# A change to a kernel

A Trainium2 kernel in raw Bass. Each change is traced through the code before it is run; then its result is given, and at the end why.

## The inputs

From the reference program:

~~~python
D_MODEL = 1024
BATCH = 1
SEQ = 256
DEPTH = 2
GRID_W = 64
CTX_LEN = 256
N_MIXERS = 2
N_GDN_LAYERS = (DEPTH + 1) // 2
N_SWA_LAYERS = DEPTH // 2
GDN_HEADS = 8
GDN_DK = D_MODEL // GDN_HEADS
GDN_DV = GDN_DK
GDN_WIDTH = GDN_HEADS * GDN_DK
GDN_CONV = 5
GDN_CHUNK = 64
GDN_IN_WIDTH = 4 * GDN_WIDTH + 4 * GDN_HEADS
SWA_Q_HEADS = 16
SWA_KV_HEADS = 4
SWA_GROUP = SWA_Q_HEADS // SWA_KV_HEADS
SWA_HEAD_DIM = D_MODEL // SWA_Q_HEADS
SWA_Q_WIDTH = SWA_Q_HEADS * SWA_HEAD_DIM
SWA_KV_WIDTH = SWA_KV_HEADS * SWA_HEAD_DIM
WINDOW = 128
ATTN_BLOCK = 128
ROPE_BASE = 10000.0
ROPE_AXIS_DIM = SWA_HEAD_DIM // 2
PEER_HEADS = 8
N_KEYS = 128
N_EXPERTS = N_KEYS * N_KEYS
PEER_TOPK = 16
PEER_D_KEY = 256
PEER_HALF = PEER_D_KEY // 2
PEER_BLOCK = 128
ADA_CHUNKS = 6
RMS_EPS = 1e-6
NEG_INF = -1e30
F32 = jnp.float32
DEPTH_2 = 1
EPS = 1e-6
ROPE_THETA = 10000.0
NEG = -1e30
M_HEADS = 4
M_DQK = 64
M_DV = 128
M_CHUNK = 64
M_CONV = 4
M_QK = M_HEADS * M_DQK
M_V = M_HEADS * M_DV
def setup_inputs(seed=0):
    out = dict(first_inputs(seed))
    for name, value in second_inputs(seed + 1).items():
        if name != "x":
            out[name + "_2"] = value
    return out
def setup_inputs(seed=0):
    import zlib
    import numpy as np
    out = dict(_drawn_inputs(seed))
    spreads = {}
    factors = {'norm1_g': 3.672,
     'gdn_norm_g': 4.63,
     'swa_sinks': 64.0,
     'norm1_w_2': 4.556,
     'm_conv_b_2': 64.0,
     'm_igate_b_2': 64.0,
     'm_out_norm_w_2': 23.82,
     'q_norm_w_2': 8.0,
     'kcmp_norm_w_2': 41.208,
     'kslc_norm_w_2': 22.202,
     'kwin_norm_w_2': 8.0,
     'cmp_k_pe_2': 50.835,
     'cmp_v_pe_2': 36.863,
     'merge_gate_b_2': 22.861,
     'norm2_w_2': 11.156,
     'ffn_conv_b_2': 22.906}
    for name, (base, spread) in spreads.items():
        noise = np.random.default_rng([zlib.crc32(name.encode()), seed]).standard_normal(out[name].shape)
        drawn = base * np.exp(spread * noise) if base else spread * noise
        out[name] = jnp.asarray(drawn.astype(out[name].dtype))
    for name, factor in factors.items():
        out[name] = (out[name] * factor).astype(out[name].dtype)
    return out
~~~

## The kernel

This version passes the check below. Parts that the changes do not touch are left out, as marked.

~~~python
from contextlib import ExitStack
import numpy as np
import concourse.bass as bass
from concourse import mybir
F32 = mybir.dt.float32
F32R = mybir.dt.float32r
U32 = mybir.dt.uint32
BF16 = mybir.dt.bfloat16
ALU = mybir.AluOpType
ACT = mybir.ActivationFunctionType
AX = mybir.AxisListType
MUL, ADD, SUB, MAX = ALU.mult, ALU.add, ALU.subtract, ALU.max
# ... lines 13 to 21 stand in the diff
        self.value = 0
        self.after = {}
# ... lines 24 to 26 left out
    def then_inc(self, signal, event, by=1):
        signal.value += by
        signal.after[event] = signal.value
        if self.ins is not None:
            self.ins.then_inc(signal.handle, by)
# ... lines 32 to 36 left out
    def wait_ge(self, signal, event):
        if not self.real:
            return
        value = signal.after[event]
        if self.past.get(signal, 0) < value:
            self.e.wait_ge(signal.handle, value)
            self.past[signal] = value
# ... lines 44 to 47 left out
class Vec(Queue):
    def tt(self, out, a, b, op):
        return Op(self.e.tensor_tensor(out, a, b, op) if self.real else None)
    def ts(self, out, a, s1, s2, op0, op1=None):
# ... lines 52 to 60 left out
    def cp(self, out, a):
        return Op(self.e.tensor_copy(out, a) if self.real else None)
    def red(self, out, a, op):
        return Op(self.e.tensor_reduce(out, a, AX.X, op) if self.real else None)
    def rcp(self, out, a):
        return Op(self.e.reciprocal(out, a) if self.real else None)
    def set(self, out, v):
        return Op(self.e.memset(out, v) if self.real else None)
# ... lines 69 to 77 left out
    def act(self, out, a, func, bias=0.0, scale=1.0, acc=None):
        if not self.real:
            return Op(None)
        if acc is None:
            return Op(self.e.activation(out, a, func, bias=bias, scale=scale))
        return Op(self.e.activation(out, a, func, bias=bias, scale=scale, accum_out=acc))
    def cp(self, out, a, scale=1.0):
        return Op(self.e.activation(out, a, ACT.Copy, scale=scale) if self.real else None)
class Pe(Queue):
    def mm(self, out, l, r, start, stop, skip=False):
        return Op(self.e.matmul(out, l, r, start=start, stop=stop, skip_group_check=skip) if self.real else None)
    def tr(self, out, a, ident):
        return Op(self.e.transpose(out, a, ident) if self.real else None)
    def mm3(self, out, l, r, start, stop, skip=False):
        self.mm(out, l[0], r[0], start, False, skip=skip)
        self.mm(out, l[0], r[1], False, False, skip=skip)
        return self.mm(out, l[1], r[0], False, stop, skip=skip)
# ... lines 95 to 103 left out
def columns(widths):
    at, out = 0, {}
    for name, w in widths:
        out[name] = (at, w)
        at += w
    return out, at
SMALL, NSMALL = columns([
    ("adab0", 48), ("adab1", 48), ("n1g0", 8), ("n1g1", 8), ("n2g0", 8), ("n2g1", 8), ("cT", 16),
    ("convw", 120), ("alog", 16), ("dtb", 16), ("gng", 1), ("sinks", 16), ("fg", 8), ("n1w2", 8),
# ... lines 113 to 119 stand in the diff
NSAC, NNSAC = columns([("perm", 128), ("cos", 256), ("sin", 256), ("caus", 256), ("cadd", 30),
                       ("cmul", 30), ("triF", 128)])
def plan(d):
    out = []
    def add(name, n, lead=(), order=None, whole=False):
# ... lines 125 to 135 left out
    def ada(n, q):
        src = d["ada"][256 * q:256 * q + 256, 512 * n:512 * n + 512]
        out.append((("ada", n, q), src.rearrange("(c p) n -> p c n", p=128), 1024, True))
    for n in range(4):
        for q in range(4):
            ada(n, q)
    out.append((("gdn_ab",), d["gdn_ab"].rearrange("(c p) n -> p c n", p=128), 256, True))
# ... lines 143 to 149 stand in the diff
        add("u", 128, (l,))
        add("v", 128, (l,))
# ... lines 152 to 156 left out
    add("w_in2", 32)
# ... lines 158 to 167 left out
class Memory:
# ... lines 169 to 172 left out
        self.at = (nc.sbuf_base + 63) // 64 * 64
        self.made = {}
    def alloc(self, stack, name, shape, dt=F32):
        size = 4
        for n in shape[1:]:
            size *= n
        at = self.at
        self.at = (at + size + 31) // 32 * 32
        assert self.at <= self.top, (name, self.at)
        stack.callback(self.back, at)
        if name not in self.made:
            self.made[name] = self.nc.alloc_sbuf_tensor_at(name, list(shape), dt, offset=at)
        return self.made[name]
    def back(self, at):
        self.at = at
    def alloc_top(self, name, shape):
        self.top -= 4 * shape[1]
        if name not in self.made:
            self.made[name] = self.nc.alloc_sbuf_tensor_at(name, list(shape), F32, offset=self.top)
        return self.made[name]
# ... lines 193 to 209 left out
def program(nc, d):
    mem = Memory(nc)
    signals = Signals(nc)
    with ExitStack() as ctx:
        bank = [ctx.enter_context(nc.psum_tensor(f"ps{i}", [128, 512], F32)) for i in range(8)]
# ... lines 215 to 218 left out
def issue(nc, d, mem, S, bank, real, ctx):
# ... lines 220 to 224 left out
    alloc = mem.alloc
    def pair(st, name, shape):
        return alloc(st, name + "h", shape, F32R), alloc(st, name + "l", shape, F32R)
    def bc(ap, shape):
        return ap.broadcast_to(shape)
# ... lines 230 to 240 left out
    small = alloc(ctx, "small", [128, NSMALL])
    cst = alloc(ctx, "cst", [128, NCONST])
    mod = alloc(ctx, "mod", [128, 2, 48, 2])
    gsc = alloc(ctx, "gsc", [128, 2, 2, 8, 2])
    eps = alloc(ctx, "eps", [128, 4])
    hi = alloc(ctx, "hi", [128, AHEAD, 1024], F32R)
    lo = alloc(ctx, "lo", [128, AHEAD, 1024], F32R)
    def sm(name):
        a, w = SMALL[name]
        return small[:, a:a + w]
# ... lines 251 to 257 stand in the diff
    act.dma(XT[:, :, :], d["xT"]).then_inc(s_x, 0, 16)
    for j, value in enumerate((EPS, 128.0 * EPS, 1.0, 0.0)):
        dve.set(eps[:, j:j + 1], value).then_inc(s_eps, j)
# ... lines 261 to 265 left out
    at = {t[0]: i for i, t in enumerate(stream)}
    slots = [ring[:, i, :] for i in range(RING)]
    slots += [mem.alloc_top(f"ring{i}", [128, 1024])[:, :] for i in range(MORE)]
    arrived = [S(f"arrived{i}") for i in range(RING + MORE)]
    s_hi, s_lo_dve, s_lo_pool, s_used = S("hi_ready"), S("lo_ready_dve"), S("lo_ready_pool"), S("tile_used")
    def slot(i):
        return i % (RING + MORE) if i < DEEP else i % RING
    before, pair_of, pair_before = {}, {}, {}
# ... lines 274 to 276 left out
        before[i] = inside.get(slot(i))
# ... lines 278 to 288 left out
    def sync():
        for i, (_, src, w, _) in enumerate(stream):
            j = before[i]
            if j is not None:
                if j in release:
                    sp.wait_ge(*release[j])
                elif whole(j):
                    sp.wait_ge(s_used, j)
# ... lines 297 to 301 left out
            sp.dma(dst, src).then_inc(arrived[slot(i)], i, 16)
    release = {}
    split = {"hi": 0, "lo": 0}
    def hi_to(i):
        while split["hi"] < min(rank[i] + AHEAD, len(splits)):
            t = splits[split["hi"]]
            if t > i + REACH:
                break
            split["hi"] += 1
            k, w = pair_of[t], stream[t][2]
            act.wait_ge(arrived[slot(t)], t)
            if pair_before[t] is not None:
                act.wait_ge(s_used, pair_before[t])
            act.cp(hi[:, k, 0:w], slots[slot(t)][:, 0:w]).then_inc(s_hi, t)
    def lo_to(i, last=None):
        while split["lo"] < min(rank[i] + AHEAD, len(splits)):
            t = splits[split["lo"]]
            if t > i + REACH or last is not None and t > last:
                break
            split["lo"] += 1
            k, w = pair_of[t], stream[t][2]
            e = dve if lo_signal(t) is s_lo_dve else pool
            e.wait_ge(s_hi, t)
            e.tt(lo[:, k, 0:w], slots[slot(t)][:, 0:w], hi[:, k, 0:w].bitcast(F32), SUB).then_inc(lo_signal(t), t)
    def tile(i):
        pe.wait_ge(lo_signal(i), i)
        return hi[:, pair_of[i], :], lo[:, pair_of[i], :]
    def proj_pe(tiles, h, a, z, ps, free, ready=None, front=1):
# ... lines 330 to 342 left out
        for n in range(front, len(tiles)):
# ... lines 344 to 349 left out
            op.then_inc(s_used, tiles[n])
            yield n
    def down_pe(tiles, rhs, banks):
        for n, i in enumerate(tiles):
# ... lines 354 to 359 left out
            op.then_inc(s_used, i)
    def tok_pe(name, n, steps, h, tiles, ps, free):
        c = 0
        for j, w in enumerate(steps):
# ... lines 364 to 368 left out
            for q in range(w):
                ws = (x[0][:, q * n:(q + 1) * n], x[1][:, q * n:(q + 1) * n])
                for tt in tiles:
                    ts = slice(tt * 128, (tt + 1) * 128)
                    op = pe.mm3(ps(tt)[:, 0:n], (h[0][:, c + q, ts], h[1][:, c + q, ts]), ws, c + q == 0, c + q == 7)
            op.then_inc(s_used, i)
# ... lines 375 to 377 left out
    n_xn = [alloc(ctx, f"n_xn{i}", [128, 512]) for i in range(3)]
    s_sq, s_sum, s_rs = S("norm_square"), S("norm_sum"), S("norm_scale")
    s_xn, s_hh = S("norm_scaled"), S("norm_hi")
    def norm_square(name, c, a, z, ready):
# ... lines 382 to 384 left out
        act.act(n_sq[c % 2][:, 0:z - a], XT[:, c, a:z], ACT.Square).then_inc(s_sq, (name, c))
    def norm_sum(name, c, a, z, b):
        pe.wait_ge(s_sq, (name, c))
        pe.mm(bank[b][:, 0:z - a], ones, n_sq[c % 2][:, 0:z - a], c == 0, c == 7).then_inc(s_sum, (name, c))
    def norm_root(name, a, z, b):
        act.wait_ge(s_sum, (name, 7))
        act.act(n_rs[:, 0:z - a], bank[b][:, 0:z - a], ACT.Sqrt, bias=eps[:, 0:1], scale=1 / 1024.0).then_inc(s_sq, (name, "root"))
    def norm_high(name, h, a, spans):
        for c in range(8):
            act.wait_ge(s_xn, (name, c))
            for lo_, hi_, scale, shift in spans:
                v = slice(lo_ - a, hi_ - a)
                sh = eps[:, 3:4] if shift is None else shift[:, c:c + 1]
                op = act.act(h[0][:, c, v], n_xn[c % 3][:, v], ACT.Identity, bias=sh)
            op.then_inc(s_hh, (name, c))
    def norm_inverse(name, w):
        dve.wait_ge(s_sq, (name, "root"))
# ... lines 402 to 408 stand in the diff
                v = slice(lo_ - a, hi_ - a)
                sh = eps[:, 3:4] if shift is None else shift[:, c:c + 1]
                op = dve.stt(h[1][:, c, v], n_xn[c % 3][:, v], sh, h[0][:, c, v].bitcast(F32), ADD, SUB)
            op.then_inc(s_xn, (name, "low", c))
        for c in range(8):
            if c >= 3:
                dve.wait_ge(s_xn, (name, "low", c - 3))
            for lo_, hi_, scale, shift in spans:
                v = slice(lo_ - a, hi_ - a)
                op = dve.stt(n_xn[c % 3][:, v], XT[:, c, lo_:hi_], scale[:, c:c + 1], n_rs[:, v], MUL, MUL)
            op.then_inc(s_xn, (name, c))
            if c >= 1:
                low(c - 1)
# ... lines 422 to 459 stand in the diff
    def gdn():
        with ExitStack() as st:
# ... lines 462 to 464 left out
            decay += [n_xn[2][:, 64 * k:64 * k + 64].rearrange("p (a b) -> p a b", a=4) for k in range(8)]
# ... lines 466 to 468 left out
            mem.free_top()
            gdn_heads(qT, kT, vT, decay, gc)
            gdn_out(vT, zT)
    def gdn_project(qT, kT, vT, zT, decay, gc):
# ... lines 473 to 485 stand in the diff
            ea = alloc(st, "g_ea", [128, 16])
            w_in = [at[("gdn_in", n)] for n in range(32)]
            i_ab = at[("gdn_ab",)]
            raw_ab = slots[slot(i_ab)][:, 0:256].rearrange("p (c n) -> p c n", n=32)
            qk = [qT[:, n, :] for n in range(8)] + [kT[:, n, :] for n in range(8)]
            AB, SUM = 4, 3
            ROOT = (12, 20)
            def tensor():
                def free(n):
                    if 4 <= n < 28:
                        pe.wait_ge(s_conv, n - 4)
# ... lines 497 to 528 stand in the diff
                            for dr, tri in ((0, "triF"), (1, "triB")):
                                a, w = GDNC[tri]
                                pe.mm(bank[6][:, tt * 16 + dr * 8:tt * 16 + dr * 8 + 8], gc[:, a:a + w],
                                      g[:, tt, dr * 8:dr * 8 + 8], True, True)
                            op = pe.mm(bank[7][:, tt * 16:tt * 16 + 16], ones, g[:, tt, :], True, True)
                        op.then_inc(s_ab, "cumulated")
                    if n - SUM in range(16):
                        sums(n - SUM)
                    if n == ROOT[0]:
                        pe.wait_ge(s_gate, "Gl")
                    for k in range(2):
# ... lines 540 to 547 stand in the diff
                    act.wait_ge(s_conv, n)
                    dst = (qT, kT, vT)[n // 8][:, n % 8, :].rearrange("p (s t) -> p s t", s=2)
                    act.act(dst, acc[n % 2][:, :, :], ACT.Silu).then_inc(s_silu, n)
                def square(j):
                    act.wait_ge(s_silu, j)
                    if j >= 2:
                        act.wait_ge(s_norm, j - 2)
                    act.act(sq[j % 2][:, :], qk[j], ACT.Square).then_inc(s_sq, j)
# ... lines 556 to 563 stand in the diff
                        act.wait_ge(arrived[slot(i_ab)], i_ab)
                        act.cp(wab[0][:, :, :], raw_ab).then_inc(s_wab, 0)
                    if 1 <= n <= 24:
                        silu(n - 1)
                    if 2 <= n <= 17:
                        square(n - 2)
# ... lines 570 to 576 stand in the diff
                        act.wait_ge(s_gate, "biased")
                        act.act(tx[1][:, :, :], tx[0][:, :, :], ACT.Abs).then_inc(s_exp, "abs")
                        act.wait_ge(s_exp, "abs")
# ... lines 580 to 586 stand in the diff
                        act.act(eG[:, :, :], Gc[:, :, :], ACT.Exp).then_inc(s_exp, "eG")
                    for k in range(2):
                        if n == ROOT[k] - 1:
                            root(k)
            def vector():
                norm_apply("g1", h, 0, 512, spans)
                cw = sm("convw")
                full = (128, 4, 16)
                def conv(n):
                    p = bank[n % 4][:, :].rearrange("p (s t) -> p s t", s=2)
                    x = acc[n % 2]
                    dve.wait_ge(s_used, w_in[n])
                    if n >= 2:
                        dve.wait_ge(s_silu, n - 2)
                    dve.ts(x[:, :, :], p, cw[:, 5 * n + 2:5 * n + 3], None, MUL).then_inc(s_conv, (n, 2))
                    before_ = 2
                    for q in (0, 1, 3, 4):
                        o = q - 2
                        to = slice(max(0, -o), 256 - max(0, o))
                        of = slice(max(0, o), 256 + min(0, o))
                        dve.wait_ge(s_conv, (n, before_))
                        dve.stt(x[:, :, to], p[:, :, of], cw[:, 5 * n + q:5 * n + q + 1], x[:, :, to], MUL,
# ... lines 609 to 617 stand in the diff
                for n in range(32):
                    lo_to(w_in[n])
                    if n == 1:
                        dve.wait_ge(s_wab, 0)
                        dve.tt(wab[1][:, :, :], raw_ab, wab[0][:, :, :].bitcast(F32), SUB).then_inc(s_gate, "wab")
                    if n < 24:
# ... lines 624 to 638 stand in the diff
                        dve.cp(Gl[:, :, :], bank[7][:, 0:64].rearrange(flat, b=16)).then_inc(s_gate, "Gl")
# ... lines 640 to 646 stand in the diff
                        if n == ROOT[k] - 1:
                            inverse(k)
# ... lines 649 to 658 stand in the diff
            release[i_ab] = (s_gate, "wab")
            meet("gdn_in")
    def gdn_heads(qT, kT, vT, decay, gc):
# ... lines 662 to 664 left out
        with ExitStack() as st:
# ... lines 666 to 681 left out
            def tensor(hd):
# ... lines 683 to 740 left out
                first = True
                for n in range(4):
# ... lines 743 to 755 left out
                    for dr in range(2):
# ... lines 757 to 764 left out
                        first = False
# ... lines 766 to 769 left out
            def scalar(hd):
                D, DT, LM, X, XT_, bv, aq, qd, kt, vn, ps = parts(hd)
                yield True
                for dr in range(2):
                    col = dr * 8 + hd
# ... lines 775 to 806 left out
            def vector(hd):
# ... lines 808 to 810 left out
                for dr in range(2):
                    col = dr * 8 + hd
# ... lines 813 to 815 left out
                for dr in range(2):
# ... lines 817 to 823 left out
                    col = dr * 8 + hd
# ... lines 825 to 846 left out
                for dr in range(2):
                    col = dr * 8 + hd
# ... lines 849 to 853 left out
                for n in range(4):
                    yield True
                    if n < 3:
                        for dr in range(2):
                            c = order[dr][n]
                            col = dr * 8 + hd
# ... lines 860 to 896 left out
    def gdn_norms(st, name, srcs, scales, then=None, finish=()):
        s_sq, s_sum, s_inv = S("gdn_square"), S("gdn_norm_sum"), S("gdn_norm_inverse")
        n = len(srcs)
        sq = [alloc(st, f"{name}sq{i}", [128, 512]) for i in range(3)]
        cols = alloc(st, f"{name}c", [128, 4 * n])
# ... lines 902 to 941 left out
    def gdn_out(O, zT):
        s_oh, s_ol, s_add = S("gdn_out_hi"), S("gdn_out_lo"), S("gdn_added")
        first = at[("gdn_out", 0)]
        with ExitStack() as st:
            OP = pair(st, "h_o", [128, 8, 512])
            def gated(n):
                dve.wait_ge(S("gdn_norm_inverse"), ("h_n", n))
                dve.stt(O[:, n, :], O[:, n, :], sm("gng")[:, 0:1], zT[:, n, :], MUL, MUL).then_inc(s_ol, ("gated", n))
# ... lines 950 to 960 left out
            g0, g1 = mods(0, 0, 0)[2], mods(0, 0, 1)[2]
# ... lines 962 to 979 left out
            def vector():
                for n in range(8):
                    lo_to(first + n)
                    ps = bank[n % 4]
                    dve.wait_ge(s_used, first + n)
                    dve.stt(XT[:, n, 0:256], ps[:, 0:256], g0[:, n:n + 1], XT[:, n, 0:256], MUL, ADD)
                    dve.stt(XT[:, n, 256:512], ps[:, 256:512], g1[:, n:n + 1], XT[:, n, 256:512], MUL, ADD).then_inc(s_add, n)
# ... lines 987 to 989 left out
    def peer(l, a, z, name, then, late=False):
# ... lines 991 to 993 left out
        A = mem.hbm(f"{name}A", (16, 128, 8, w))
        G = mem.hbm(f"{name}G", (w // 32, 128, 128, 32))
        with ExitStack() as st:
# ... lines 997 to 999 left out
            with ExitStack() as s1:
                R = alloc(s1, f"{name}R", [128, 14848 + 2064 * nt])
# ... lines 1002 to 1008 stand in the diff
            peer_up(l, nt, name, h, A, G, R, ga, groups)
# ... lines 1010 to 1018 left out
    def peer_up(l, nt, name, h, A, G, R, ga, groups):
        s_keys, s_q, s_score, s_top = S("keys_loaded"), S("query_copied"), S("score_sum"), S("routed")
        s_pick, s_exp, s_turn = S("picked"), S("gate_exp"), S("route_turned")
# ... lines 1022 to 1027 left out
        def scr(n):
            at_ = used[0]
            used[0] += n
            return R[:, at_:at_ + n]
        first = scr(8192)
# ... lines 1033 to 1035 left out
        second = scr(6656)
# ... lines 1037 to 1048 left out
        ab = scr(128 * nt)
# ... lines 1050 to 1059 left out
        wq = [at[("wq", l, i)] for i in range(16)]
# ... lines 1061 to 1277 left out
        after, b_sum = then
# ... lines 1279 to 1343 left out
    def ada_late(st):
        s_load = [S(f"late_loaded{i}") for i in range(4)]
        s_row, s_silu, s_dot = S("late_cond_loaded"), S("late_cond"), S("late_dot")
# ... lines 1347 to 1355 left out
        def load(i):
            if i == 0:
                act.dma(row[:, :, :], d["crow"]).then_inc(s_row, 0, 16)
            if i == 4:
                act.wait_ge(s_row, 0)
                act.act(row[:, :, :], row[:, :, :], ACT.Silu).then_inc(s_silu, 0)
# ... lines 1362 to 1366 left out
        def dot(i):
            if i % 2 == 0 and 6 <= i < 118:
# ... lines 1369 to 1372 left out
                for j, col in enumerate(used[k]):
                    if col >= 2:
                        dve.wait_ge(s_dot, col - 2)
                    dve.dot(rest[col % 2], tiles[k % 4][:, :], row[:, j, :], dots[:, col:col + 1]).then_inc(s_dot, col)
            if i == 118:
# ... lines 1378 to 1382 left out
                dve.tt(mod[:, 1, 16:48, 0], dots[:, 48:80], sm("adab1")[:, 16:48], ADD).then_inc(s_mod, "late")
                ada_scale(1, 0, "late")
                ada_scale(1, 1, "late", (0,))
        return load, dot
    def swa():
        s_load, s_raw, s_rot, s_sin = S("swa_constants"), S("swa_copied"), S("swa_rotated"), S("swa_swapped")
        s_qk, s_vec, s_exp, s_add = S("swa_mm"), S("swa_vec"), S("swa_act"), S("swa_added")
        first = at[("swa_in", 0)]
        out = at[("swa_out", 0)]
        W = 5
# ... lines 1393 to 1399 stand in the diff
                a, w = SWAC[name]
                return c_[:, a:a + w]
# ... lines 1402 to 1416 left out
            def projected():
# ... lines 1418 to 1431 left out
                for n in proj_pe([first + 8 + n for n in range(2)], h, 0, 512, lambda n: bank[n], lambda n: pe.wait_ge(s_raw, 4 + n)):
# ... lines 1433 to 1441 left out
            def rotate_act():
                for n in range(8):
                    hi_to(first + n)
                    act.wait_ge(s_used, first + n)
                    act.cp(qr[:, n, :], ps_in(n)[:, 0:256]).then_inc(s_raw, n)
                for n in range(2):
                    hi_to(first + 8 + n)
                    act.wait_ge(s_used, first + 8 + n)
# ... lines 1450 to 1454 left out
                act.wait_ge(s_used, at[("swa_v", 1)])
# ... lines 1456 to 1475 left out
            def attend_pe(u):
# ... lines 1477 to 1479 left out
                rows = slice(64 * par, 64 * par + 64)
# ... lines 1481 to 1506 left out
            def attend_dve(u):
                c, par = units[u]
                hd = (c // 4) * 8 + par * 4 + c % 4
                rows = slice(64 * par, 64 * par + 64)
# ... lines 1511 to 1536 left out
                dve.tt(oT[1][rows, c, :], bank[6 + u % 2][rows, 0:256], oT[0][rows, c, :].bitcast(F32), SUB).then_inc(s_vec, (u, "out"))
            def attend_act(u):
                c, par = units[u]
                hd = (c // 4) * 8 + par * 4 + c % 4
                rows = slice(64 * par, 64 * par + 64)
# ... lines 1542 to 1559 left out
                act.cp(oT[0][rows, c, :], bank[6 + u % 2][rows, 0:256]).then_inc(s_exp, (u, "oh"))
# ... lines 1561 to 1581 left out
            def out_dve():
                for n in range(8):
                    lo_to(out + n)
                    dve.wait_ge(s_used, out + n)
                    dve.stt(XT[:, n, 0:256], ps_in(n)[:, 0:256], g0[:, n:n + 1], XT[:, n, 0:256], MUL, ADD).then_inc(s_add, n)
            out_pe()
            out_act()
            out_dve()
    def hybrid():
# ... lines 1591 to 1597 stand in the diff
                a, w = NSAC[name]
                return c_[:, a:a + w]
# ... lines 1600 to 1623 left out
    def final_norm():
        s_fin = S("final_normed")
        norm_inverse("b0", 256)
        for c in range(8):
            dve.stt(XT[:, c, 0:256], XT[:, c, 0:256], sm("fg")[:, c:c + 1], n_rs[:, 0:256], MUL, MUL).then_inc(s_fin, c)
        for c in range(8):
            norm_square("b1", c, 0, 256, lambda c: act.wait_ge(s_fin, c))
            norm_sum("b1", c, 0, 256, 6)
        norm_root("b1", 0, 256, 6)
    def hybrid_project(st, h, t):
        s_out, s_conv, s_silu = S("hybrid_copied"), S("hybrid_conv"), S("hybrid_silu")
        first = at[("w_in2", 0)]
        pad = [alloc(st, f"b_pad{i}", [128, 259]) for i in range(2)]
        acc = [alloc(st, f"b_acc{i}", [128, 256]) for i in range(2)]
        def tensor():
            for n in proj_pe([first + n for n in range(32)], h, 0, 256, lambda n: bank[n % 4],
                             lambda n: pe.wait_ge(s_out, n - 4) if n >= 4 else None, normed("b1"), 3):
# ... lines 1641 to 1643 left out
        def scalar():
            act.wait_ge(s_conv, "zero")
            def silu(n):
                act.wait_ge(s_conv, n)
                act.act(t["mqk"][:, n, :], acc[n % 2][:, :], ACT.Silu, bias=sm("mcb")[:, n:n + 1]).then_inc(s_silu, n)
# ... lines 1649 to 1699 left out
    def memory(t, bk):
        s_vec, s_act, s_mm = S("memory_vec"), S("memory_act"), S("memory_mm")
        mqk, mv, vsw, hm = t["mqk"], t["mv"], t["vsw"], t["hm"]
        with ExitStack() as st:
# ... lines 1704 to 1729 left out
            def recall_pe(hd):
                rows = slice(64 * (hd % 2), 64 * (hd % 2) + 64)
# ... lines 1732 to 1810 left out
    def memory_norm(t, hmp):
        s_sq, s_sum, s_vec = S("memory_square"), S("memory_norm_sum"), S("memory_normed")
        mo, hm = t["mo"], t["hm"]
        with ExitStack() as st:
            rs, sq = ([alloc(st, f"m_{n}{i}", [128, 256]) for i in range(4)] for n in ("r", "q"))
# ... lines 1816 to 1834 left out
    def rotate_heads(t, bk):
        s_sq, s_mm, s_vec = S("heads_square"), S("heads_mm"), S("heads_vec")
        work = [(t["nq"][:, c, :], "qn") for c in range(4)] + [(t[k][:, :], w) for k, w in
                                                              (("kc", "kcn"), ("ks", "ksn"), ("kw", "kwn"))]
        with ExitStack() as st:
            rs, tmp, xs, sq = ([alloc(st, f"hn_{n}{i}", [128, 256]) for i in range(3)] for n in ("r", "t", "x", "s"))
# ... lines 1841 to 1942 left out
    def sparse(t, bk, on):
# ... lines 1944 to 1946 left out
        with ExitStack() as st:
# ... lines 1948 to 1958 left out
            def tensor(u):
                c, gq = units[u]
                rows = slice(64 * gq, 64 * gq + 64)
# ... lines 1962 to 1998 left out
            def vector(u):
                c, gq = units[u]
                rows = slice(64 * gq, 64 * gq + 64)
# ... lines 2002 to 2041 left out
            def scalar(u):
                c, gq = units[u]
                rows = slice(64 * gq, 64 * gq + 64)
# ... lines 2045 to 2070 left out
    def merge(st, t, hmp, on):
# ... lines 2072 to 2099 left out
        def square(n):
            norm_square("f1", n, 0, 256, lambda n: act.wait_ge(s_add, n))
        def vector():
            lo_to(up_n[3])
            dve.wait_ge(s_used, up_n[3])
# ... lines 2105 to 2110 left out
            dve.tt(y[:, :, :], y[:, :, :], tmp[:, :, :], ADD).then_inc(s_y, "y")
            dve.wait_ge(s_yh, 0)
            dve.tt(yp[1][:, :, :], y[:, :, :], yp[0][:, :, :].bitcast(F32), SUB).then_inc(s_y, "low")
            for n in range(8):
                lo_to(out[n])
                dve.wait_ge(s_used, out[n])
                dve.tt(XT[:, n, 0:256], bank[n % 4][:, 0:256], XT[:, n, 0:256], ADD).then_inc(s_add, n)
# ... lines 2118 to 2120 left out
    def mlp():
        s_pad, s_conv, s_gelu = S("mlp_padded"), S("mlp_conv"), S("mlp_gelu")
        s_prod, s_high, s_res, s_out = S("mlp_product"), S("mlp_hi"), S("output_added"), S("output_stored")
        up = [at[("ffn_up", (n // 2) + 22 * (n % 2))] for n in range(44)]
# ... lines 2125 to 2131 stand in the diff
            pad = [alloc(st, f"f_pad{i}", [128, 258]) for i in range(3)]
            acc = [alloc(st, f"f_acc{i}", [128, 256]) for i in range(3)]
# ... lines 2134 to 2146 left out
            def scalar():
                act.wait_ge(s_conv, "zero")
                for n in range(22):
# ... lines 2150 to 2152 left out
                    act.wait_ge(s_used, up[2 * n])
# ... lines 2154 to 2163 left out
            def gelu(n):
# ... lines 2165 to 2167 left out
                act.act(gl[n % 3][:, :], acc[n % 3][:, :], ACT.Gelu, bias=sm("fcb")[:, n:n + 1]).then_inc(s_gelu, n)
# ... lines 2169 to 2171 left out
            def vector():
                for p in pad:
                    dve.set(p[:, :], 0.0).then_inc(s_conv, "zero")
                cw = sm("fcw")
                def product(n):
                    dve.wait_ge(s_used, up[2 * n + 1])
# ... lines 2178 to 2182 left out
                for n in range(22):
# ... lines 2184 to 2188 left out
                    dve.ts(a[:, :], p[:, 0:256], cw[:, 3 * n:3 * n + 1], None, MUL).then_inc(s_conv, (n, 0))
                    for q in range(1, 3):
                        dve.wait_ge(s_conv, (n, q - 1))
                        dve.stt(a[:, :], p[:, q:q + 256], cw[:, 3 * n + q:3 * n + q + 1], a[:, :], MUL,
                                ADD).then_inc(s_conv, (n, q) if q < 2 else n)
# ... lines 2194 to 2203 left out
                dve.wait_ge(s_used, dn[21])
                for m in range(8):
                    dve.tt(XT[:, m, 0:256], bank[m // 2][:, (m % 2) * 256:(m % 2 + 1) * 256], XT[:, m, 0:256],
                           ADD).then_inc(s_res, m)
# ... lines 2208 to 2216 left out
    peer(0, 0, 512, "pa", ("s1", 0), late=True)
# ... lines 2218 to 2220 left out
def constants():
    i = np.arange(128)
# ... lines 2223 to 2229 stand in the diff
        b = 1 << s
        m = ((part // b) % 2 == 1) & (free // b == part // b - 1)
        gd[f"m0{s}"] = m * 1.0
        gd[f"m1{s}"] = m.T * 1.0
    tok = np.arange(256)
    inv = (10000.0 ** (-np.arange(0, 32, 2, dtype=f) / f(32))).astype(f)
    dd = i % 64
    pos = np.where(dd[:, None] < 32, (tok // 64)[None, :], (tok % 64)[None, :]).astype(f)
    ang = pos * inv[dd % 16][:, None]
    perm = np.zeros((128, 128))
# ... lines 2240 to 2267 left out
def layout(x):
    a = {k: np.asarray(v) for k, v in x.items()}
    def cols(v):
        return v.reshape(-1, 128).T
    def up(w):
        n = w.shape[-1] // 128
        return w.reshape(8, 128, n, 128).transpose(2, 1, 0, 3).reshape(n, 128, 1024)
    def rows(v):
# ... lines 2276 to 2343 left out
~~~

## The check

Each version is built for the chip and then run in the instruction-level simulator with its race detector on. The run must end, and the outputs must be finite and agree with the reference within bounds. A version can fail by a data race, a semaphore race, a deadlock, NaN or inf, wrong values, a read of memory that it has not written, or a refusal by the build. The simulator fills memory that was never written with NaN and refuses most reads of bytes that still belong to an earlier tile. The race detector takes semaphore waits and drains, with what follows from them, as order. Queue order serves between TensorE's matmuls and transposes, except in the row-tile case below; on another engine it does not order a compute instruction's write after an earlier compute instruction's read, whatever the distance. It also counts as data races, when nothing orders them, two engines on one PSUM bank and 32-partition quadrant, reads included; two matmuls from different row tiles of one tiling mode into one bank and quadrant; and two Pool instructions in which different Q7 cores both read or both write the same 16 partitions, the cores being counted from each operand's start partition. A wait on an engine's compute instruction covers its earlier compute instructions. Most reads of SBUF or PSUM bytes last written under another tensor's name are refused, padding included.

## Change 1, to the kernel above

~~~diff
--- before.py
+++ after.py
@@ -13,9 +13,10 @@
 BIG = 1e30
 EPS = 1e-6
 RING = 3
-MORE, DEEP = 4, 73
+MORE, DEEP = 3, 73
 AHEAD = 3
 REACH = 4
+ADA_BEHIND = ((), (0,), (1,), (2, 3))
 class Signal:
     def __init__(self, handle):
         self.handle = handle
@@ -113,7 +114,7 @@
     ("mcw", 16), ("mcb", 4), ("mib", 4), ("mfb", 4), ("mon", 4), ("qn", 1), ("kcn", 1), ("ksn", 1),
     ("kwn", 1), ("kpe", 16), ("vpe", 16), ("mgb", 16), ("n2w2", 8), ("fcw", 66), ("fcb", 22),
 ])
-CONST, NCONST = columns([("ident", 128), ("ones", 128), ("bones", 128), ("iota", 128)])
+CONST, NCONST = columns([("ident", 128), ("ones", 128), ("bones", 128), ("iota", 128), ("hot", 15)])
 GDNC, NGDNC = columns([("negI", 128), ("triF", 128), ("triB", 128), ("U", 128), ("L", 128)]
                       + [(f"m{d}{s}", 128) for d in range(2) for s in range(7)])
 SWAC, NSWAC = columns([("perm", 128), ("cos", 256), ("sin", 256), ("mask", 512)])
@@ -143,7 +144,8 @@
     for n in range(32):
         add("gdn_in", 32, order=[n])
         if 4 <= n < 28:
-            ada(4 + (n - 4) // 4, n % 4)
+            for q in ADA_BEHIND[n % 4]:
+                ada(4 + (n - 4) // 4, q)
     add("gdn_out", 8)
     def peer(l):
         add("wq", 16, (l,))
@@ -251,7 +253,7 @@
     def cc(name):
         a, w = CONST[name]
         return cst[:, a:a + w]
-    ident, ones, bones, iota = cc("ident"), cc("ones"), cc("bones"), cc("iota")
+    ident, ones, bones, iota, hot = cc("ident"), cc("ones"), cc("bones"), cc("iota"), cc("hot")
     s_small, s_cst, s_x, s_eps = S("small_loaded"), S("constants_loaded"), S("x_loaded"), S("eps_set")
     act.dma(small[:, :], d["small"]).then_inc(s_small, 0, 16)
     act.dma(cst[:, :], d["cst"]).then_inc(s_cst, 0, 16)
@@ -402,7 +404,6 @@
         dve.rcp(n_rs[:, 0:w], n_rs[:, 0:w]).then_inc(s_rs, name)
         dve.wait_ge(s_rs, name)
     def norm_apply(name, h, a, z, spans):
-        norm_inverse(name, z - a)
         def low(c):
             dve.wait_ge(s_hh, (name, c))
             for lo_, hi_, scale, shift in spans:
@@ -422,38 +423,60 @@
         low(7)
     def normed(name):
         return lambda c: pe.wait_ge(s_xn, (name, "low", c))
-    s_cond, s_ada, s_mod = S("cond_ready"), S("ada_product"), S("ada_params")
-    cond = alloc(ctx, "cond", [128, 8, 2])
-    def ada_pe(n, q, b, at_, first):
+    s_cond, s_row, s_col, s_mod = S("cond_ready"), S("ada_row"), S("ada_column"), S("ada_params")
+    cond = mem.alloc_top("cond", [128, 1024])[:, :].rearrange("p (c j) -> p c j", c=8)
+    rows = n_xn[0:2]
+    def ada_pe(n, q, b):
         i = at[("ada", n, q)]
         pe.wait_ge(arrived[slot(i)], i)
-        w = slots[slot(i)]
+        for j in range(2):
+            op = pe.mm(bank[b][:, :], cond[:, 2 * q + j, :], slots[slot(i)][:, 512 * j:512 * j + 512],
+                       q == 0 and j == 0, q == 3 and j == 1)
+        op.then_inc(s_used, i)
+    def ada_evict(n, b):
+        act.wait_ge(s_used, at[("ada", n, 3)])
+        if n >= 2:
+            act.wait_ge(s_col, n - 2)
+        act.cp(rows[n % 2][0:2, :], bank[b][0:2, :]).then_inc(s_row, n)
+    def ada_turn(n, b, col):
+        pe.wait_ge(s_row, n)
         for k in range(4):
-            m = 4 * n + k
-            for j in range(2):
-                op = pe.mm(bank[b][:, at_ + 2 * m:at_ + 2 * m + 2], w[:, 512 * j + 128 * k:512 * j + 128 * k + 128],
-                           cond[:, 2 * q + j, :], first and k == 0 and j == 0, q == 3 and j == 1, skip=True)
-        op.then_inc(s_used, i)
+            op = pe.mm(bank[b][:, col + 2 * k:col + 2 * k + 2], rows[n % 2][0:2, k * 128:(k + 1) * 128], ident[0:2, 0:2],
+                       True, True)
+        op.then_inc(s_col, n)
+    def ada_bias(m, z, b, tag):
+        dve.tt(mod[:, 0, m:z, :], bank[b][:, 0:2 * (z - m)].rearrange("p (n j) -> p n j", j=2),
+               bc(sm("adab0")[:, m:z].unsqueeze(2), (128, z - m, 2)), ADD).then_inc(s_mod, tag)
     def ada_scale(l, q, tag, js=(0, 1)):
         dve.wait_ge(s_mod, tag)
         for j in js:
             op = dve.stt(gsc[:, l, q, :, j], mod[:, l, 24 * q + 8:24 * q + 16, j], 1.0, sm(f"n{q + 1}g{l}"), ADD, MUL)
         op.then_inc(s_mod, (l, q))
     def start():
-        act.act(cond[:, :, :], sm("cT").rearrange("p (c j) -> p c j", j=2), ACT.Silu).then_inc(s_cond, 0)
+        dve.set(cond[:, :, :], 0.0).then_inc(s_cond, "zero")
+        act.wait_ge(s_cond, "zero")
+        act.act(cond[:, :, 0:2], sm("cT").rearrange("p (c j) -> p c j", j=2), ACT.Silu).then_inc(s_cond, 0)
+        pe.wait_ge(s_cond, 0)
+        for t in range(16):
+            ada_pe(t // 4, t % 4, 2 + t // 4)
+            if t >= 8:
+                norm_sum("g1", t - 8, 0, 512, 7)
+            if t >= 5 and t % 4 == 1:
+                ada_turn(t // 4 - 1, 6, 8 * (t // 4 - 1))
+        ada_turn(3, 6, 24)
         for c in range(8):
             norm_square("g1", c, 0, 512, lambda c: act.wait_ge(s_x, 0))
+            if c in (1, 3, 5):
+                ada_evict(c // 2, 2 + c // 2)
         norm_root("g1", 0, 512, 7)
-        pe.wait_ge(s_cond, 0)
-        for t in range(16):
-            ada_pe(t // 4, t % 4, 6, 0, t == 0)
-            if t >= 8:
-                norm_sum("g1", t - 8, 0, 512, 7)
+        ada_evict(3, 5)
+        hi_to(at[("gdn_in", 0)])
         dve.wait_ge(s_x, 0)
-        dve.wait_ge(s_used, at[("ada", 3, 3)])
-        dve.tt(mod[:, 0, 0:16, :], bank[6][:, 0:32].rearrange("p (n j) -> p n j", j=2),
-               bc(sm("adab0")[:, 0:16].unsqueeze(2), (128, 16, 2)), ADD).then_inc(s_mod, "first")
+        norm_inverse("g1", 512)
+        dve.wait_ge(s_col, 3)
+        ada_bias(0, 16, 6, "first")
         ada_scale(0, 0, "first")
+        lo_to(at[("gdn_in", 0)])
     def mods(l, q, j):
         return gsc[:, l, q, :, j], mod[:, l, 24 * q:24 * q + 8, j], mod[:, l, 24 * q + 16:24 * q + 24, j]
     start()
@@ -473,13 +496,15 @@
         s_conv, s_silu, s_wab = S("gdn_conv"), S("gdn_silu"), S("gdn_wab_hi")
         s_ab, s_gate, s_exp = S("gdn_ab_sum"), S("gdn_gates"), S("gdn_exp")
         s_sq, s_norm, s_inv = S("gdn_square"), S("gdn_norm_sum"), S("gdn_norm_inverse")
+        s_turn = S("gdn_ab_turned")
         g, beta, Gc, nGc, Gl, cd, eG, bG, kd = decay
         with ExitStack() as st:
             h = pair(st, "g_h", [128, 8, 512])
             spans = [(0, 256, *mods(0, 0, 0)[0:2]), (256, 512, *mods(0, 0, 1)[0:2])]
             acc = [alloc(st, f"g_acc{i}", [128, 2, 256]) for i in range(2)]
             sq = [alloc(st, f"g_sq{i}", [128, 512]) for i in range(2)]
-            cols = alloc(st, "g_cols", [128, 64])
+            inv = [alloc(st, f"g_inv{i}", [128, 512]) for i in range(2)]
+            abT = inv[0]
             ab = alloc(st, "g_ab", [128, 4, 32])
             wab = pair(st, "g_wab", [128, 8, 32])
             tx = [alloc(st, f"g_t{i}", [128, 4, 16]) for i in range(3)]
@@ -497,32 +522,33 @@
                     elif n >= 28:
                         pe.wait_ge(s_silu, ("z", n - 4))
                 def sums(j):
+                    k = j % 8
                     pe.wait_ge(s_sq, j)
                     if j == 8:
                         pe.wait_ge(s_sq, ("root", 0))
-                    for c in range(4):
-                        op = pe.mm(bank[5][:, 4 * j + c:4 * j + c + 1], sq[j % 2][:, c * 128:(c + 1) * 128], ones[:, 0:1],
-                                   True, True)
-                    op.then_inc(s_norm, j)
+                    pe.mm(bank[5][0:8, :], hot[:, 7 - k:15 - k], sq[j % 2][:, :], k == 0, k == 7).then_inc(s_norm, j)
                 def spread(j):
                     if j % 8 == 0:
                         pe.wait_ge(s_inv, ("inverse", j // 8))
                     if j >= 2:
                         pe.wait_ge(s_inv, j - 2)
-                    for c in range(4):
-                        op = pe.mm(bank[6 + j % 2][:, c * 128:(c + 1) * 128],
-                                   bc(cols[:, 4 * j + c:4 * j + c + 1], (128, 128)), ident, True, True)
-                    op.then_inc(s_norm, ("spread", j))
+                    k = j % 8
+                    pe.mm(bank[6 + j % 2][:, :], bc(ident[0:8, k:k + 1], (8, 128)), inv[j // 8][0:8, :], True,
+                          True).then_inc(s_norm, ("spread", j))
                 for n in proj_pe(w_in, h, 0, 512, lambda n: bank[n % 4], free, normed("g1"), 3):
                     if n == AB:
                         pe.wait_ge(s_gate, "wab")
+                        for c in range(8):
+                            op = pe.mm3(bank[6][0:32, :], (wab[0][:, c, :], wab[1][:, c, :]), (h[0][:, c, :], h[1][:, c, :]),
+                                        c == 0, c == 7)
+                        op.then_inc(s_ab, "ab")
+                    if n == AB + 1:
+                        pe.wait_ge(s_gate, "abT")
                         for tt in range(4):
-                            ts = slice(tt * 128, (tt + 1) * 128)
-                            for c in range(8):
-                                op = pe.mm3(bank[6][:, 32 * tt:32 * tt + 32], (h[0][:, c, ts], h[1][:, c, ts]),
-                                            (wab[0][:, c, :], wab[1][:, c, :]), c == 0, c == 7)
-                        op.then_inc(s_ab, "ab")
-                    if n == AB + 4:
+                            op = pe.mm(bank[7][:, 32 * tt:32 * tt + 32], abT[0:32, tt * 128:(tt + 1) * 128], ident[0:32, 0:32],
+                                       True, True)
+                        op.then_inc(s_turn, 0)
+                    if n == AB + 5:
                         pe.wait_ge(S("gdn_constants"), 0)
                         pe.wait_ge(s_gate, "g")
                         for tt in range(4):
@@ -540,8 +566,14 @@
                         if n - ROOT[k] in range(4):
                             spread(8 * k + 2 * (n - ROOT[k]))
                             spread(8 * k + 2 * (n - ROOT[k]) + 1)
+                    m = 4 + (n - 4) // 4
                     if 4 <= n < 28:
-                        ada_pe(4 + (n - 4) // 4, n % 4, 4, 0, n == 4)
+                        for q in ADA_BEHIND[n % 4]:
+                            if q == 0 and m > 4:
+                                pe.wait_ge(s_mod, ("block", m - 1))
+                            ada_pe(m, q, 4)
+                    if 8 <= n <= 28 and n % 4 == 0:
+                        ada_turn(m - 1, 4, 0)
             def scalar():
                 norm_high("g1", h, 0, spans)
                 def silu(n):
@@ -556,8 +588,7 @@
                 def root(k):
                     act.wait_ge(s_norm, 8 * k + 7)
                     scale, bias = ((128.0, eps[:, 1:2]), (1.0, eps[:, 0:1]))[k]
-                    act.act(cols[:, 32 * k:32 * k + 32], bank[5][:, 32 * k:32 * k + 32], ACT.Sqrt, bias=bias,
-                            scale=scale).then_inc(s_sq, ("root", k))
+                    act.act(inv[k][0:8, :], bank[5][0:8, :], ACT.Sqrt, bias=bias[0:8], scale=scale).then_inc(s_sq, ("root", k))
                 for n in range(32):
                     hi_to(w_in[n])
                     if n == 1:
@@ -570,7 +601,9 @@
                     if n >= 24:
                         act.wait_ge(s_used, w_in[n])
                         act.act(zT[:, n - 24, :], bank[n % 4][:, :], ACT.Silu).then_inc(s_silu, ("z", n))
-                    if n == AB + 1:
+                    if 8 <= n <= 28 and n % 4 == 0:
+                        ada_evict(3 + (n - 4) // 4, 4)
+                    if n == AB + 2:
                         act.wait_ge(s_gate, "ab")
                         act.act(beta[:, :, :], ab[:, :, 16:32], ACT.Sigmoid).then_inc(s_exp, "beta")
                         act.act(ea[:, :], sm("alog"), ACT.Exp).then_inc(s_exp, "ea")
@@ -580,7 +613,7 @@
                         act.act(tx[1][:, :, :], tx[1][:, :, :], ACT.Exp, scale=-1.0).then_inc(s_exp, "exp")
                         act.wait_ge(s_exp, "exp")
                         act.act(tx[2][:, :, :], tx[1][:, :, :], ACT.Ln, bias=eps[:, 2:3]).then_inc(s_exp, "ln")
-                    if n == AB + 6:
+                    if n == AB + 7:
                         act.wait_ge(s_gate, "kd")
                         act.act(cd[:, :, :], Gl[:, :, :], ACT.Exp)
                         act.act(kd[:, :, :], kd[:, :, :], ACT.Exp)
@@ -609,9 +642,8 @@
                                 ADD).then_inc(s_conv, (n, q) if q < 4 else n)
                         before_ = q
                 def inverse(k):
-                    c = cols[:, 32 * k:32 * k + 32]
                     dve.wait_ge(s_sq, ("root", k))
-                    dve.rcp(c, c).then_inc(s_inv, ("inverse", k))
+                    dve.rcp(inv[k][0:8, :], inv[k][0:8, :]).then_inc(s_inv, ("inverse", k))
                 def scale(j):
                     dve.wait_ge(s_norm, ("spread", j))
                     dve.tt(qk[j], qk[j], bank[6 + j % 2][:, :], MUL).then_inc(s_inv, j)
@@ -624,15 +656,18 @@
                         conv(n)
                     if n == AB:
                         dve.wait_ge(s_ab, "ab")
-                        dve.cp(ab[:, :, :], bank[6][:, 0:128].rearrange("p (a b) -> p a b", b=32)).then_inc(s_gate, "ab")
+                        dve.cp(abT[0:32, :], bank[6][0:32, :]).then_inc(s_gate, "abT")
+                    if n == AB + 1:
+                        dve.wait_ge(s_turn, 0)
+                        dve.cp(ab[:, :, :], bank[7][:, 0:128].rearrange("p (a b) -> p a b", b=32)).then_inc(s_gate, "ab")
                         dve.wait_ge(s_gate, "ab")
                         dve.tt(tx[0][:, :, :], ab[:, :, 0:16], bc(sm("dtb").unsqueeze(1), full), ADD).then_inc(s_gate, "biased")
-                    if n == AB + 2:
+                    if n == AB + 3:
                         dve.wait_ge(s_exp, "ln")
                         dve.stt(tx[0][:, :, :], tx[0][:, :, :], 0.0, tx[2][:, :, :], MAX, ADD).then_inc(s_gate, "softplus")
                         dve.wait_ge(s_gate, "softplus")
                         dve.stt(g[:, :, :], tx[0][:, :, :], -1.0, bc(ea[:, :].unsqueeze(1), full), MUL, MUL).then_inc(s_gate, "g")
-                    if n == AB + 5:
+                    if n == AB + 6:
                         flat = "p (a b) -> p a b"
                         dve.wait_ge(s_ab, "cumulated")
                         dve.cp(Gc[:, :, :], bank[6][:, 0:64].rearrange(flat, b=16)).then_inc(s_gate, "Gc")
@@ -640,7 +675,7 @@
                         dve.wait_ge(s_gate, "Gl")
                         dve.ts(nGc[:, :, :], Gc[:, :, :], -1.0, None, MUL)
                         dve.tt(kd[:, :, :], Gl[:, :, :], Gc[:, :, :], SUB).then_inc(s_gate, "kd")
-                    if n == AB + 7:
+                    if n == AB + 8:
                         dve.wait_ge(s_exp, "eG")
                         dve.tt(bG[:, :, :], eG[:, :, :], beta[:, :, :], MUL)
                     for k in range(2):
@@ -649,10 +684,11 @@
                         if n - ROOT[k] in range(4):
                             scale(8 * k + 2 * (n - ROOT[k]))
                             scale(8 * k + 2 * (n - ROOT[k]) + 1)
-                dve.wait_ge(s_used, at[("ada", 9, 3)])
-                dve.tt(mod[:, 0, 16:40, :], bank[4][:, 32:80].rearrange("p (n j) -> p n j", j=2),
-                       bc(sm("adab0")[:, 16:40].unsqueeze(2), (128, 24, 2)), ADD).then_inc(s_mod, "second")
-                ada_scale(0, 1, "second")
+                    if 8 <= n <= 28 and n % 4 == 0:
+                        m = 3 + (n - 4) // 4
+                        dve.wait_ge(s_col, m)
+                        ada_bias(4 * m, 4 * m + 4, 4, ("block", m))
+                ada_scale(0, 1, ("block", 9))
             tensor()
             scalar()
             vector()
@@ -1002,7 +1038,9 @@
             Ag = [alloc(st, f"{name}Ag{i}", [128, 8, w]) for i in range(2)]
             Gg = [alloc(st, f"{name}Gg{i}", [128, w // 32, 8, 32]) for i in range(2)]
             spans = [(b, e, m[0], m[1]) for b, e, m in halves]
+            hi_to(at[("wq", l, 0)])
             norm_high(name, h, a, spans)
+            norm_inverse(name, w)
             norm_apply(name, h, a, z, spans)
             act.dma(R[:, 8192:10240], d["keys"][l]).then_inc(S("keys_loaded"), name, 16)
             groups = peer_groups(name, A, G, Ag, Gg)
@@ -1393,7 +1431,10 @@
         with ExitStack() as st:
             h = pair(st, "s_h", [128, 8, 512])
             spans = [(0, 256, *mods(1, 0, 0)[0:2]), (256, 512, *mods(1, 0, 1)[0:2])]
+            hi_to(first)
             norm_high("s1", h, 0, spans)
+            norm_inverse("s1", 512)
+            lo_to(first)
             norm_apply("s1", h, 0, 512, spans)
             c_ = alloc(st, "s_c", [128, NSWAC])
             def sk(name):
@@ -1591,7 +1632,10 @@
         with ExitStack() as st:
             h = pair(st, "b_h", [128, 8, 256])
             final_norm()
+            hi_to(at[("w_in2", 0)])
             norm_high("b1", h, 0, [(0, 256, sm("n1w2"), None)])
+            norm_inverse("b1", 256)
+            lo_to(at[("w_in2", 0)])
             norm_apply("b1", h, 0, 256, [(0, 256, sm("n1w2"), None)])
             c_ = alloc(st, "b_c", [128, NNSAC])
             def bk(name):
@@ -2125,7 +2169,10 @@
         dn = [at[("ffn_dn", n)] for n in range(22)]
         with ExitStack() as st:
             h = pair(st, "f_h", [128, 8, 256])
+            hi_to(up[0])
             norm_high("f1", h, 0, [(0, 256, sm("n2w2"), None)])
+            norm_inverse("f1", 256)
+            lo_to(up[0])
             norm_apply("f1", h, 0, 256, [(0, 256, sm("n2w2"), None)])
             av = pair(st, "f_av", [128, 22, 256])
             pr = [alloc(st, f"f_pr{i}", [128, 256]) for i in range(3)]
@@ -2223,7 +2270,7 @@
     f = np.float32
     part, free = i[:, None], i[None, :]
     cst = {"ident": np.eye(128), "ones": np.ones((128, 128)), "bones": (part // 64 == free // 64) * 1.0,
-           "iota": np.tile(i, (128, 1)) * 1.0}
+           "iota": np.tile(i, (128, 1)) * 1.0, "hot": np.tile(np.arange(15) == 7, (128, 1)) * 1.0}
     gd = {"negI": -np.eye(128), "triF": (part <= free) * 1.0, "triB": (part >= free) * 1.0,
           "U": (free > part) * BIG, "L": (free < part) * BIG}
     for s in range(7):
~~~

### Trace

1. Hunks in order.
 - `MORE` goes 4→3 and `ADA_BEHIND` is new.
 - Constant `hot` (15 columns) is added.
 - The stream order inside gdn_in changes.
 - `norm_inverse` leaves `norm_apply`.
 - The ada product becomes a row product. `cond` sits at the top as [128,1024], `rows = n_xn[0:2]`, and signals `s_row`, `s_col` are new. Start uses banks 2–5, 6 and 7.
 - gdn_project gets `inv[0..1]`, `abT = inv[0]` and `s_turn`. Sums go to bank 5 rows 0–7, the ab product to bank 6, its turn to bank 7, and ada to bank 4.
 - AB stages shift by one iteration.
 - peer, swa, hybrid and mlp gain an early `hi_to`, an explicit `norm_inverse`, and `lo_to` except in peer.

2. Stream and slots. 16 ada + gdn_ab + 32 gdn_in + 24 ada = 73, so `DEEP` still fits. Indices: gdn_in 0–4 at 17–21, 5 at 22, ada 23, gdn_in 6 at 24, ada 25, gdn_in 7 at 26, ada 27 and 28, gdn_in 8 at 29. With six slots, can `hi_to` wait for a tile whose slot frees too late? At ACT n=3, tile 22 needs 16, released by `(s_gate, "wab")` in DVE iteration 1. At n=8 the furthest tile is 32, needing 26, done by PE n=7. At n=9 tile 34 needs 28, an ada tile of PE body 7. At n=11 tile 38 needs 32, which is gdn_in 10. At the end 73 (slot 1) follows 67 and 74 (slot 2) follows 68, both ada tiles of body 27. Each need lies behind ACT's position.

3. Start as queues. PE at t=5 runs `ada_turn(0)`, needing `evict(0)`, which ACT issues after c=1. At t=9 `norm_sum(1)` precedes `ada_turn(1)`, and ACT reaches c=3 once sums 0 and 1 are in. At t=13 the turn of 2 follows sum 5, and `evict(2)` comes after square 5. Turn 3 is after t=15, and `evict(3)` follows `norm_root`, which needs sum 7. Squares 6 and 7 need only sums 4 and 5 if `n_sq` alternates by two; that wait is on an unprinted line. No cycle shows. Waits on events issued later in the text rely on the non-real pass: `wait_ge` returns when not real while `then_inc` records.

4. `cond`: who writes columns 2–127? `dve.set(cond[:, :, :], 0.0)`, then ACT writes 0:2 after `s_cond` "zero", and PE waits `s_cond` 0. The two increments on that semaphore are ordered, 1 then 2. The product is lhsT [128,128], rhs [128,512], and rows 0–1 of the bank hold the two conditions. Chunk `2*q + j` matches weight rows 256q+128j+p. The turn gives out[:, 2k+j] from [2,128] and a 2×2 identity, which matches column m=4n+k.

5. Bank ownership in start. Banks 2–5 are read by ACT evictions, and PE waits `s_row` for each before its turn, so later PE writes to 2–5 are ordered. Bank 6 is read by `ada_bias`; PE next writes it at n=4 after `s_gate` "wab", a later DVE instruction. Repeated start flags in bank 6 clear bits, not data, as the Trainium skill says on PSUM, so the four eight-column groups survive.

6. `rows` share n_xn[0] and n_xn[1] with `norm_apply`. DVE waits `s_col` 3 before `ada_bias` and so before its first n_xn write. The next eviction, block 4 at ACT n=8, overwrites n_xn[0], read by DVE `low(6)` and ACT `norm_high`. It waits `s_used` of ada(4,3). PE reached that after `normed("g1")` through low 7, and low follows `s_hh`, so both reads are covered. Block n also waits `s_col` n-2. The decay views printed lie in n_xn[2]; the place of the ninth view, `g`, is on a line not shown.

7. Ada in bank 4, n=8: `ada_evict(4, 4)`, PE `ada_turn(4, 4, 0)`, DVE `ada_bias(16, 20, ...)`. At n=9 q=0, m=5 waits ("block", 4), which DVE gives at the end of iteration 8. Does that stall DVE against PE? Iteration 8 needs PE body 8, which needs ACT iteration 8, which needs PE body 7. The last trip n=28 turns block 9. Bank 4 therefore changes hands only through waits. mod columns 16–39 are all filled before `ada_scale(0, 1, ("block", 9))`.

8. ab path. lhsT wab [128,32], rhs h [128,512] give bank 6[0:32]. DVE copies it to `abT` at n=4; PE turns it at n=5 in four 32-column pieces; DVE copies ab at n=5. ACT n=6 waits "ab" and "biased"; DVE n=7 waits "ln"; PE n=9 waits "g" before writing banks 6 and 7; DVE n=10 reads them. ACT n=11 waits "kd"; DVE n=12 waits "eG"; PE n=12 waits "Gl" before spreading into 6 and 7. The shifted chain stays ahead of `ROOT[0]`.

9. Sums. `hot[:, 7 - k:15 - k]` has its one at column k, so row k gets square j and the others add zero; start at k=0, stop at k=7. j=8 waits root 0 before clearing bank 5. Root 0 overwrites `abT` bytes: it waits `s_norm` 7 (PE n=10), later than the PE read at n=5 and the DVE write before it. `bias[0:8]` matches the eight partitions. Spread: lhsT column k of ident over 8 rows broadcast to 128 selects inv row k. At n=11 PE waits ACT's root 0, which needs only PE n=10. Blocks with K of 2, 8 and 32 all start at partition 0, and where they follow K=128 products in a bank an ACT or DVE wait stands between.

10. Moved `norm_inverse`. All five `norm_apply` callers have one: gdn through start, the rest printed. `n_rs` is complete by the `s_rs` wait inside it. The early `hi_to` calls wait on arrivals and previous pair users that belong to finished sections; early `lo_to` waits `s_hi`. `lo` reuse follows `s_hi`, which follows `s_used`.

11. Space. The top holds 3×4096 + 4096, the same as before. gdn_project gains 4096−256 = 3840 bytes; ctx gains `hot` at 60 and loses 64. The total depends on unprinted allocations (gc, the norm buffers, the base), so it cannot be formed. The swap of a ring tile for `cond` keeps the top size equal.

12. Weighing. No printed line fails. Space in gdn_project and the unseen place of `g` are the residual doubts. The riskiest access is eviction into n_xn[0] at n=8, closed by `act.wait_ge(s_used, at[("ada", n, 3)])` behind PE's `normed` waits. The forecast is a pass.

Verdict before the run: it passes the check (chance of passing: 80 in 100).

### Result

The version failed with a data race.

~~~text
RaceCondition: Single-core race (core 0)
READ(gsc_54) without proper synchronization with prior op WRITE(gsc_54) which is DVE instruction #8, but this READ is only synchronized with DVE instructions through #7.
Prior Instruction I-416 : DVE TensorScalarPtr wait:S[ada_params]>=1 out=[dt.float32@gsc_54_set:[[64, 128], [2, 8]]] in=[dt.float32@mod_53_set+16:[[192, 128], [2, 8]], 1, dt.float32@small_51_set+96:[[509, 128], [1, 8]]] op0=AluOpType.add reverse0=False op1=AluOpType.mult reverse1=False apply_transpose=False is_tensor_scalar_addr=False is_scalar_tensor_tensor=True is_tensor_tensor_scan=False negate_second_output=False 
Current Instruction I-1729 : DVE TensorScalarPtr out=[dt.float32@n_xn0_64_set:[[512, 128], [1, 256]]] in=[dt.float32@XT_49_set:[[4096, 128], [1, 256]], dt.float32@gsc_54_set:[[64, 128], [2, 1]], dt.float32@n_rs_63_set:[[512, 128], [1, 256]]] op0=AluOpType.mult reverse0=False op1=AluOpType.mult reverse1=False apply_transpose=False is_tensor_scalar_addr=False is_scalar_tensor_tensor=True is_tensor_tensor_scan=False negate_second_output=False 
~~~

## Trying a fix

The write is I-416, DVE instruction #8: `ada_scale(0, 0, "first")` fills `gsc` for condition 0 after a wait for `ada_params` at 1. The reader is I-1729, the first `stt` of `norm_apply("g1", ...)` into `n_xn0`, also on DVE. Counting four `eps` sets, `cond`, the reciprocal and `ada_bias`, that wait reaches #7 only. Formerly `norm_apply` began with `norm_inverse`, whose `s_rs` wait came after `ada_scale` and covered it; the change moved `norm_inverse("g1", 512)` ahead of `ada_scale`. A repair has to wait on `(0, 0)`, which the second `stt`, #9, increments and which covers #8. The end of `start` serves, leaving the early inverse in place. The other printed callers still run `norm_inverse` between `ada_scale` and `norm_apply`, so they need nothing.

~~~diff
--- before.py
+++ after.py
@@ -477,4 +477,5 @@
         ada_bias(0, 16, 6, "first")
         ada_scale(0, 0, "first")
+        dve.wait_ge(s_mod, (0, 0))
         lo_to(at[("gdn_in", 0)])
     def mods(l, q, j):
~~~

The wait asks for `s_mod` at 2, reached by DVE's own two earlier increments, so it cannot deadlock. It covers both `gsc` writes before `norm_apply` reads them. Later `s_mod` increments come from DVE behind this wait, so no semaphore race follows, and no memory is added. The build already placed every tensor. What remains is a fault that this early stop hid, such as the place of `g` or a value error in the new products. Chance of passing: 82 in 100.

The patched version passed the check.

The run confirms the missing wait: with it the patched version, which was not run on a chip, ends within bounds, so neither the place of `g` nor the new products hid a second fault. The patch cures the fault and keeps the early `norm_inverse`. DVE now waits for its own two `gsc` writes before `lo_to(at[("gdn_in", 0)])`. No other printed place needs mending. The sentence "A repair has to wait on `(0, 0)`" was too strict: a wait on any later DVE instruction issued before `norm_apply`, or a drain there, would also cover both writes.

## Why change 1 failed

The rule comes from the check's own message: a DVE read of bytes that an earlier DVE instruction wrote needs a wait that reaches that write, or a drain, which the check also takes as order.

Harm on a chip is unclear. The Trainium skill's VectorE page says DRAIN does not make a same-engine read-after-write safe, having measured stale per-partition scalars, but one intervening DVE op removed that, and here the second `stt` stands between.

The trace in hindsight. Step 10 went wrong. It closed the moved `norm_inverse` on "`n_rs` is complete by the `s_rs` wait inside it", checking only the buffer that the function writes. It never asked what else that wait ordered.

Listing the DVE queue after the change would have shown the gap: `norm_inverse("g1", 512)`, `ada_bias`, `ada_scale`, `lo_to`, then `norm_apply`, with no DVE wait on `(0, 0)`.

Step 12's "No printed line fails", its choice of the eviction into n_xn[0] as the riskiest access and its forecast of a pass fall with step 10. Step 5 followed the `ada_bias` read of bank 6 but not the `gsc` values derived from it. Step 12's doubts about space and the place of `g` did not come true in the patched version.

To carry over. When a call containing a same-engine wait is moved earlier on an engine other than TensorE, list every access that is now issued after the instruction which that wait counts. Check that each later conflicting access on that engine, per-partition scalar operands included, has another wait or a drain covering it.
